# Last channel block of the 31-tap conformer convolution: tap products on the scalar engine, running sum on Pool

A Trainium2 kernel in raw Bass, reviewed for correctness before it was run.

## The reference

~~~python
import jax, jax.numpy as jnp
from jax import lax
import numpy as np
D_MODEL = 1024
BATCH = 1
SEQ = 512
DEPTH = 2
DEC_BATCH = 8
DEC_SEQ = 1
PAST_LEN = 4096
PAGE_SIZE = 128
CHUNK = 128
A_GROUPS = 4
D_A = D_MODEL // 2
A_GROUP_DIM = D_A // A_GROUPS
D_B = D_MODEL // 2
CONV_B_WIDTH = 3
D_C = D_MODEL // 2
CONV_C_WIDTH = 31
N_BRANCHES = 3
D_BR = D_MODEL // 2
D_IN = 2 * D_A + 3 * D_B + 2 * D_C + N_BRANCHES * D_MODEL
N_KEYS = 128
N_EXPERTS = N_KEYS * N_KEYS
PEER_HEADS = 8
PEER_TOPK = 16
D_KEY = 256
D_KEY_HALF = D_KEY // 2
PEER_BLOCK = 128
EPS = 1e-6
kernel_name = "gated_branch_chunkmlp_shortconv_conformer_peer_decode"
def rmsnorm(x, g):
    xf = x.astype(jnp.float32)
    y = xf * lax.rsqrt(jnp.mean(xf * xf, axis=-1, keepdims=True) + EPS)
    return (y * g.astype(jnp.float32)).astype(x.dtype)
def layernorm(x, g, b):
    xf = x.astype(jnp.float32)
    mu = jnp.mean(xf, axis=-1, keepdims=True)
    var = jnp.mean(jnp.square(xf - mu), axis=-1, keepdims=True)
    y = (xf - mu) * lax.rsqrt(var + EPS)
    return (y * g.astype(jnp.float32) + b.astype(jnp.float32)).astype(x.dtype)
def causal_dwconv(hist, z, w):
    width, ch = w.shape
    zz = jnp.concatenate([hist.astype(z.dtype), z], axis=1)
    y = lax.conv_general_dilated(zz, w[:, None, :].astype(z.dtype), window_strides=(1,), padding='VALID',
                                 dimension_numbers=('NWC', 'WIO', 'NWC'), feature_group_count=ch)
    return y, zz[:, -(width - 1):]
def chunk_spatial_gate(u, v, w_s, b_s):
    bsz, t, _ = v.shape
    pad = (-t) % CHUNK
    vp = jnp.pad(v, ((0, 0), (0, pad), (0, 0)))
    nc = vp.shape[1] // CHUNK
    vc = vp.reshape(bsz, nc, CHUNK, A_GROUPS, A_GROUP_DIM)
    mask = jnp.tril(jnp.ones((CHUNK, CHUNK), dtype=bool))
    w = jnp.where(mask[None], w_s, jnp.zeros_like(w_s)).astype(v.dtype)
    mixed = jnp.einsum('gts,bcsgd->bctgd', w, vc) + jnp.transpose(b_s).astype(v.dtype)[None, None, :, :, None]
    mixed = mixed.reshape(bsz, nc * CHUNK, D_A)[:, :t]
    return u * mixed
def peer(h, w_query, sub_keys, expert_u, expert_v):
    bsz, t, d = h.shape
    xf = h.reshape(bsz * t, d)
    n = xf.shape[0]
    pad = (-n) % PEER_BLOCK
    blocks = jnp.pad(xf, ((0, pad), (0, 0))).reshape(-1, PEER_BLOCK, d)
    def one_block(xb):
        q = (xb @ w_query).reshape(PEER_BLOCK, PEER_HEADS, 2, D_KEY_HALF)
        s = jnp.einsum('thpk,hpnk->thpn', q, sub_keys).astype(jnp.float32)
        s_top, i_top = lax.top_k(s, PEER_TOPK)
        cand = s_top[:, :, 0, :, None] + s_top[:, :, 1, None, :]
        cand_idx = i_top[:, :, 0, :, None] * N_KEYS + i_top[:, :, 1, None, :]
        cand = cand.reshape(PEER_BLOCK, PEER_HEADS, PEER_TOPK * PEER_TOPK)
        cand_idx = cand_idx.reshape(PEER_BLOCK, PEER_HEADS, PEER_TOPK * PEER_TOPK)
        best, pos = lax.top_k(cand, PEER_TOPK)
        idx = jnp.take_along_axis(cand_idx, pos, axis=-1)
        g = jax.nn.softmax(best, axis=-1)
        u = expert_u[idx]
        v = expert_v[idx]
        a = jax.nn.gelu(jnp.einsum('td,thkd->thk', xb, u))
        return jnp.einsum('thk,thkd->td', (g * a.astype(jnp.float32)).astype(v.dtype), v)
    out = lax.map(one_block, blocks).reshape(-1, d)[:n]
    return out.reshape(bsz, t, d).astype(h.dtype)
def trunk_layer(x, c, hist_b, hist_c, norm_g, ada_w, ada_b, w_in, ln_a_g, ln_a_b, w_spatial, b_spatial,
                conv_b_w, conv_c_w, conv_c_b, ln_c_g, ln_c_b, w_branch, w_out,
                peer_w_query, peer_sub_keys, peer_u, peer_v):
    bsz, t, d = x.shape
    mod = (jax.nn.silu(c) @ ada_w + ada_b)[:, None, :]
    shift1, scale1, gate1, shift2, scale2, gate2 = jnp.split(mod, 6, axis=-1)
    h = rmsnorm(x, norm_g[0]) * (1.0 + scale1) + shift1
    z = h @ w_in
    sizes = [D_A, D_A, D_B, D_B, D_B, D_C, D_C]
    cuts = [int(s) for s in np.cumsum(sizes)]
    ua, va, hb, bb, cb, ac, gc, zg = jnp.split(z, cuts, axis=-1)
    ua = jax.nn.gelu(ua)
    va = layernorm(jax.nn.gelu(va), ln_a_g, ln_a_b)
    ya = chunk_spatial_gate(ua, va, w_spatial, b_spatial)
    conv_in_b = cb * hb
    conv_out_b, new_hist_b = causal_dwconv(hist_b, conv_in_b, conv_b_w)
    yb = bb * conv_out_b
    glu = ac * jax.nn.sigmoid(gc)
    conv_out_c, new_hist_c = causal_dwconv(hist_c, glu, conv_c_w)
    yc = jax.nn.silu(layernorm(conv_out_c + conv_c_b, ln_c_g, ln_c_b))
    gates = jax.nn.sigmoid(zg).reshape(bsz, t, N_BRANCHES, d)
    merged = (gates[:, :, 0] * (ya @ w_branch[0]) + gates[:, :, 1] * (yb @ w_branch[1])
              + gates[:, :, 2] * (yc @ w_branch[2]))
    x = x + gate1 * (merged @ w_out)
    h2 = rmsnorm(x, norm_g[1]) * (1.0 + scale2) + shift2
    x = x + gate2 * peer(h2, peer_w_query, peer_sub_keys, peer_u, peer_v)
    return x, va, new_hist_b, new_hist_c
def setup_inputs(seed: int = 0) -> dict:
    key = jax.random.key(seed)
    ks = jax.random.split(key, 30)
    f32 = jnp.float32
    nrm = lambda k, shape, s: jax.random.normal(k, shape, f32) * s
    return {
        "x_prompt": nrm(ks[0], (BATCH, SEQ, D_MODEL), 1.0),
        "x_sample": nrm(ks[1], (DEC_BATCH, DEC_SEQ, D_MODEL), 1.0),
        "c_prompt": nrm(ks[2], (BATCH, D_MODEL), 1.0),
        "c_sample": nrm(ks[3], (DEC_BATCH, D_MODEL), 1.0),
        "state_conv_b": nrm(ks[4], (DEPTH, DEC_BATCH, CONV_B_WIDTH - 1, D_B), 0.5),
        "state_conv_c": nrm(ks[5], (DEPTH, DEC_BATCH, CONV_C_WIDTH - 1, D_C), 0.5),
        "norm_g": 1.0 + nrm(ks[6], (DEPTH, 2, D_MODEL), 0.1),
        "final_g": 1.0 + nrm(ks[7], (D_MODEL,), 0.1),
        "ada_w": nrm(ks[8], (DEPTH, D_MODEL, 6 * D_MODEL), 0.5 * D_MODEL ** -0.5),
        "ada_b": nrm(ks[9], (DEPTH, 6 * D_MODEL), 0.05),
        "w_in": nrm(ks[10], (DEPTH, D_MODEL, D_IN), D_MODEL ** -0.5),
        "ln_a_g": 1.0 + nrm(ks[11], (DEPTH, D_A), 0.1),
        "ln_a_b": nrm(ks[12], (DEPTH, D_A), 0.1),
        "w_spatial": nrm(ks[13], (DEPTH, A_GROUPS, CHUNK, CHUNK), CHUNK ** -0.5),
        "b_spatial": 1.0 + nrm(ks[14], (DEPTH, A_GROUPS, CHUNK), 0.1),
        "conv_b_w": nrm(ks[15], (DEPTH, CONV_B_WIDTH, D_B), CONV_B_WIDTH ** -0.5),
        "conv_c_w": nrm(ks[16], (DEPTH, CONV_C_WIDTH, D_C), CONV_C_WIDTH ** -0.5),
        "conv_c_b": nrm(ks[17], (DEPTH, D_C), 0.1),
        "ln_c_g": 1.0 + nrm(ks[18], (DEPTH, D_C), 0.1),
        "ln_c_b": nrm(ks[19], (DEPTH, D_C), 0.1),
        "w_branch": nrm(ks[20], (DEPTH, N_BRANCHES, D_BR, D_MODEL), D_BR ** -0.5),
        "w_out": nrm(ks[21], (DEPTH, D_MODEL, D_MODEL), D_MODEL ** -0.5),
        "peer_w_query": nrm(ks[22], (DEPTH, D_MODEL, PEER_HEADS * D_KEY), D_MODEL ** -0.5),
        "peer_sub_keys": nrm(ks[23], (DEPTH, PEER_HEADS, 2, N_KEYS, D_KEY_HALF), D_KEY_HALF ** -0.5),
        "peer_u": nrm(ks[24], (DEPTH, N_EXPERTS, D_MODEL), D_MODEL ** -0.5),
        "peer_v": nrm(ks[25], (DEPTH, N_EXPERTS, D_MODEL), PEER_HEADS ** -0.5),
    }
def reference(x_prompt, x_sample, c_prompt, c_sample, state_conv_b, state_conv_c,
              norm_g, final_g, ada_w, ada_b, w_in, ln_a_g, ln_a_b, w_spatial, b_spatial,
              conv_b_w, conv_c_w, conv_c_b, ln_c_g, ln_c_b, w_branch, w_out,
              peer_w_query, peer_sub_keys, peer_u, peer_v):
    bp = x_prompt.shape[0]
    xp, xs = x_prompt, x_sample
    zero_b = jnp.zeros((bp, CONV_B_WIDTH - 1, D_B), x_prompt.dtype)
    zero_c = jnp.zeros((bp, CONV_C_WIDTH - 1, D_C), x_prompt.dtype)
    v_s_list, hb_p_list, hb_s_list, hc_p_list, hc_s_list = [], [], [], [], []
    for l in range(DEPTH):
        lw = (norm_g[l], ada_w[l], ada_b[l], w_in[l], ln_a_g[l], ln_a_b[l], w_spatial[l], b_spatial[l],
              conv_b_w[l], conv_c_w[l], conv_c_b[l], ln_c_g[l], ln_c_b[l], w_branch[l], w_out[l],
              peer_w_query[l], peer_sub_keys[l], peer_u[l], peer_v[l])
        xp, _, hb_p, hc_p = trunk_layer(xp, c_prompt, zero_b, zero_c, *lw)
        xs, v_s, hb_s, hc_s = trunk_layer(xs, c_sample, state_conv_b[l], state_conv_c[l], *lw)
        v_s_list.append(v_s)
        hb_p_list.append(hb_p)
        hb_s_list.append(hb_s)
        hc_p_list.append(hc_p)
        hc_s_list.append(hc_s)
    y_prompt = rmsnorm(xp, final_g)
    y_sample = rmsnorm(xs, final_g)
    new_chunk_v_sample = jnp.stack(v_s_list)
    new_conv_b_prompt = jnp.stack(hb_p_list)
    new_conv_b_sample = jnp.stack(hb_s_list)
    new_conv_c_prompt = jnp.stack(hc_p_list)
    new_conv_c_sample = jnp.stack(hc_s_list)
    return (y_prompt, y_sample, new_chunk_v_sample, new_conv_b_prompt, new_conv_b_sample,
            new_conv_c_prompt, new_conv_c_sample)
_drawn_inputs = setup_inputs
def setup_inputs(seed=0):
    import zlib
    import numpy as np
    out = dict(_drawn_inputs(seed))
    spreads = {}
    factors = {'b_spatial': 2.833, 'ln_c_g': 2.865, 'ln_c_b': 3.403}
    for name, (base, spread) in spreads.items():
        noise = np.random.default_rng([zlib.crc32(name.encode()), seed]).standard_normal(out[name].shape)
        drawn = base * np.exp(spread * noise) if base else spread * noise
        out[name] = __import__('jax').numpy.asarray(drawn.astype(out[name].dtype))
    for name, factor in factors.items():
        out[name] = (out[name] * factor).astype(out[name].dtype)
    return out
~~~

## The kernel before

This version passed the check below.

Parts that the change does not touch are left out, as marked.

~~~python
from contextlib import ExitStack
import concourse.bass as bass
from concourse import mybir
F32 = mybir.dt.float32
F32R = mybir.dt.float32r
U32 = mybir.dt.uint32
ALU = mybir.AluOpType
ACT = mybir.ActivationFunctionType
AX_X = mybir.AxisListType.X
P = 128
D = 1024
KC = D // P
SEQ = 512
NS = 8
T = SEQ + NS
HT = T // 2
H1P = SEQ - HT
NC = 1 + NS
DEPTH = 2
BC = 4
WB, WC = 3, 31
EPS = 1e-6
NMOD = 6 * KC
HEADS, TOPK = 8, 16
HP = 2 * HEADS
NBLK = 128
ND = 392
GT = T - ND
RT_TOK, RT_N = 98, 4
ROUTED = RT_N + 1
PIECES = 11
GS = 7
GB = 28
GBN = ND // GB
NSUB = ND // GS
PICKS = HEADS * TOPK
ROWS = 5
NEG = -3.0e38
T_V, T_U, T_B, T_C, T_BB, T_BR, T_O, T_Q, T_EU, T_ED = 0, 4, 8, 16, 24, 28, 64, 72, 88, 216
NT = T_ED + NBLK
RAW_PER_SLOT = NT // 4
MIX, FIRST_UP = 5, HP // 4
MIXED = MIX * FIRST_UP
# ... lines 44 to 46 left out
BATCHES = NMOD // 4
FIRST_BATCHES = 2 * KC // 4
OWN_STEPS = (3, 3, 4, 5, *range(6, 14), *range(T_BB, T_BR), *range(T_BR, T_BR + 16))
GAP_1, GAP_2 = T_V + 1, T_O + KC
NEXT_STEPS = (*range(T_BR + 24, T_O + 2), GAP_2, GAP_2)
TILE_STEP = {4 * FIRST_BATCHES + n: (0, w) for n, w in enumerate(OWN_STEPS)}
# ... lines 53 to 56 left out
RAW_TILES = [g for g in sorted(TILE_STEP) if TILE_STEP[g][1] != GAP_1]
# ... lines 58 to 68 left out
M_BR, M_O, M_Q, M_EU, M_ED = 28, 76, 84, 100, 228
NM = M_ED + NBLK
G_BR, G_O, G_Q, G_EU, G_ED = 24, 72, 80, 96, 224
NG = G_ED // 2
G_FROM = FIRST_UP + ROUTED * PIECES
G_END = G_FROM + NSUB
def row_turns(l, k):
    return l * -(-(PICKS - k % ROWS) // ROWS) + (k // ROWS + 1)
FIRST_ADD, LAST_ADD = 8, 124
# ... lines 78 to 83 left out
BATCH = PICKS // 8
AHEAD = BATCH + BATCH // 2
PAR = {}
# ... lines 87 to 92 left out
NPAR = _at
# ... lines 94 to 109 left out
UPDATE_ORDER = (4, 5, 6, 7, 0, 1, 2, 3)
def build(nc, stream, x_t, c_t, final_g, ada_params, params, hist_b, hist_c, sub_keys,
          y_out, v_out, hb_p, hb_s, hc_p, hc_s):
    hidden_dram = nc.dram_tensor("hidden_dram", (P, NBLK, ND), F32).ap()
    gate_dram = nc.dram_tensor("gate_dram", (GBN // 2, P, NBLK // 4, 2, 4 * GB), F32).ap()
    hid_tok = nc.dram_tensor("hid_tok", (P, NBLK, GT), F32).ap()
# ... lines 116 to 118 left out
    with ExitStack() as ctx:
        def sb(stack, name, shape, dt=F32):
            return stack.enter_context(nc.sbuf_tensor(name, shape, dt))
        def sem(name):
            return ctx.enter_context(nc.semaphore(name))
# ... lines 124 to 149 left out
        samples_c = ExitStack()
        prod_c = sb(samples_c, "prod_c", [P, NS, WC])
        samples_c.close()
        trunk = ExitStack()
        sq = sb(trunk, "sq", [P, 2, T])
        rstd = sb(trunk, "rstd", [P, T])
        merged = sb(trunk, "merged", [P, KC, T])
        glu = sb(trunk, "glu", [P, BC, WC - 1 + SEQ])
        glu_s = sb(trunk, "glu_s", [P, BC, NS, WC])
        ys = sb(trunk, "ys", [P, 3, BC, T])
        taps = ExitStack()
        pool_tmp = sb(taps, "pool_tmp", [P, SEQ])
        mix_t = sb(taps, "mix_t", [P, SEQ])
        taps.close()
        centred = ExitStack()
        mean = sb(centred, "mean", [P, T])
# ... lines 166 to 244 left out
        pg = ctx.enter_context(nc.psum_tensor("pg", [P, 2, 2, 512], F32))
        pm = ctx.enter_context(nc.psum_tensor("pm", [P, 4, 512], F32))
        raw_in = [sem(f"raw_in{s}") for s in range(4)]
        cond_in, x_in, fin_in, ada_par_in = sem("cond_in"), sem("x_in"), sem("fin_in"), sem("ada_par_in")
        first_in = [sem(f"first_in{b}") for b in range(FIRST_BATCHES)]
        ada_in = [sem("ada_in0"), sem("ada_in1")]
        gap_in = sem("gap_in")
        par_in = sem("par_in")
        keys_in = sem("keys_in")
        consts = sem("consts")
        passed = sem("passed")
        silu_ready = sem("silu_ready")
        ada_used, ada_row_ready, ada_prod, mod_taken = (sem(n) for n in ("ada_used", "ada_row_ready", "ada_prod", "mod_taken"))
        sq_ready, sq_used = sem("sq_ready"), sem("sq_used")
        std_ready, nb_ready, hi_of_nb, a_part = (sem(n) for n in ("std_ready", "nb_ready", "hi_of_nb", "a_part"))
        hi_ready, lo_ready = sem("hi_ready"), sem("lo_ready")
        prod = sem("prod")
        pg_free = [sem("pg_free0"), sem("pg_free1")]
        v_prod, v_gelu, v_stats, v_std, v_ready = (sem(n) for n in ("v_prod", "v_gelu", "v_stats", "v_std", "v_ready"))
        trunk_init, mask_done = sem("trunk_init"), sem("mask_done")
        fac_ready, fac_used = sem("fac_ready"), sem("fac_used")
        u_ready = sem("u_ready")
        cin_ready, glu_ready = sem("cin_ready"), sem("glu_ready")
        vt_prod, vt_ready, mix_prod, mix_free = (sem(n) for n in ("vt_prod", "vt_ready", "mix_prod", "mix_free"))
        early_out, late_out = sem("early_out"), sem("late_out")
        conv_pool, conv_ready = sem("conv_pool"), sem("conv_ready")
        src_ready = sem("src_ready")
        yhi_ready, y_ready = sem("yhi_ready"), sem("y_ready")
        sig_ready, sig_used = sem("sig_ready"), sem("sig_used")
        c_sum, c_cent, c_sq, c_sqsum, c_std, c_norm = (sem(n) for n in ("c_sum", "c_cent", "c_sq", "c_sqsum", "c_std", "c_norm"))
        merged_ready, mhi_ready, merged_split = sem("merged_ready"), sem("mhi_ready"), sem("merged_split")
        x_mid, x_upd, x_smp = sem("x_mid"), sem("x_upd"), sem("x_smp")
        q_ready, s_prod, s_copied, s_used = (sem(n) for n in ("q_ready", "s_prod", "s_copied", "s_used"))
        e_in, e_out, picks_ready, rt_prod, rt_ready = (sem(n) for n in ("e_in", "e_out", "picks_ready", "rt_prod", "rt_ready"))
        hid_ready = sem("hid_ready")
        hid_out = [sem(f"hid_out{s}") for s in range(4)]
        one_ready, g_prod, g_free = (sem(n) for n in ("one_ready", "g_prod", "g_free"))
        g_out = [sem("g_out0"), sem("g_out1")]
        ghi_of_picks, one_lo_ready, gate_hi_taken = sem("ghi_of_picks"), sem("one_lo_ready"), sem("gate_hi_taken")
        at_ready = sem("at_ready")
        row_in = [sem(f"row_in{s}") for s in range(ROWS)]
        row_used = sem("row_used")
        elem_in = [sem(f"elem_in{q}") for q in range(PICKS // BATCH)]
        down_done, smp_prod = sem("down_done"), sem("smp_prod")
        down_in = [sem(f"down_in{b}") for b in range(3)]
        gated, ghi_ready, g_ready = sem("gated"), sem("ghi_ready"), sem("g_ready")
        y_fin, y_done = sem("y_fin"), sem("y_done")
        counts_from_one = [mod_taken, lo_ready, *pg_free, s_prod, s_copied, *hid_out, *g_out, g_free, rt_ready, rt_prod]
        counts_from_two = [g_prod]
        own_act, own_dve, own_pool = sem("own_act"), sem("own_dve"), sem("own_pool")
        def p_(name, rows=slice(0, P)):
            a, b = PAR[name]
            return par[rows, a:b]
# ... lines 298 to 315 left out
        first_tiles = [raw[:, :, :, :], *(t[:, 0:4 * KC * P].rearrange("p (s k m) -> p s k m", s=4, k=KC) for t in (
            merged[:, :, :].rearrange("p k t -> p (k t)"), ys[:, :, :, :].rearrange("p b c t -> p (b c t)"))), last_first[:, :, :, :]]
        gap_tiles = [t[:, 0:KC * P].rearrange("p (k m) -> p k m", k=KC) for z in range(2) for t in (
            hid_in01[:, z].rearrange("p j t -> p (j t)"), gate_in01[:, z].rearrange("p b x -> p (b x)"))]
# ... lines 320 to 323 left out
        PARTS = ((0, 0, HT, 0, HT), (1, 0, H1P, HT, SEQ))
# ... lines 325 to 373 left out
        def _(pool):
# ... lines 375 to 389 left out
            for l in range(DEPTH):
# ... lines 391 to 395 left out
                for c in range(BC):
                    pool.dma_start(glu_s[:, c, :, 0:WC - 1], hist_c[bass.ds(l, 1)].rearrange(
                        "o p c s w -> p (o c) s w")[:, c]).then_inc(par_in, 16)
                    pool.dma_start(cin_s[:, c, :, 0:WB - 1], hist_b[bass.ds(l, 1)].rearrange(
# ... lines 400 to 402 left out
                own.do(pool.memset(cin[:, :, 0:WB - 1], 0.0))
                own.do(pool.memset(glu[:, :, 0:WC - 1], 0.0))
                own.settle()
                pool.sem_inc(trunk_init, 1)
                pool.wait_ge(par_in, (l + 1) * (16 * (1 + 2 * BC)))
                pool.sem_inc(passed, 1)
                w_s = p_("w_s").rearrange("p (g t) -> p g t", g=BC)
                own.do(pool.affine_select(out=w_s, in_=w_s, compare_op=ALU.is_ge, fill=0.0, base=0,
                                          pattern=[[0, BC], [1, P]], channel_multiplier=-1))
                own.settle()
                pool.sem_inc(mask_done, 1)
                pool.wait_ge(v_ready, l + 1)
                pool.sem_inc(passed, 1)
                pool.dma_start(v_out[bass.ds(l, 1)].rearrange("o s d -> (o s) d"), v_tok[P - NS:P, 4, :]).then_inc(early_out, 16)
                pool.wait_ge(cin_ready, l + 1)
                pool.sem_inc(passed, 1)
                pool.dma_start(hb_p[bass.ds(l, 1)].rearrange("o p c w -> p (o c) w"), cin[:, :, SEQ:SEQ + WB - 1]).then_inc(early_out, 16)
                for c in range(BC):
                    pool.dma_start(hb_s[bass.ds(l, 1)].rearrange("o p c s w -> p (o c) s w")[:, c], cin_s[:, c, :, 1:WB]).then_inc(early_out, 16)
                pool.wait_ge(glu_ready, l + 1)
                pool.sem_inc(passed, 1)
                pool.dma_start(hc_p[bass.ds(l, 1)].rearrange("o p c w -> p (o c) w"), glu[:, :, SEQ:SEQ + WC - 1]).then_inc(late_out, 16)
                for c in range(BC):
                    pool.dma_start(hc_s[bass.ds(l, 1)].rearrange("o p c s w -> p (o c) s w")[:, c], glu_s[:, c, :, 1:WC]).then_inc(late_out, 16)
                c = BC - 1
                w_c = p_("conv_c").rearrange("p (c w) -> p c w", c=BC)
                own.link(pool.tensor_scalar(ys[:, 2, c, 0:SEQ], glu[:, c, 0:SEQ], w_c[:, c, 0:1],
                                            p_("conv_c_b")[:, c:c + 1], ALU.mult, ALU.add))
                for k in range(1, WC):
                    own.link(pool.tensor_scalar(pool_tmp[:, :], glu[:, c, k:k + SEQ], w_c[:, c, k:k + 1], None, ALU.mult))
                    own.link(pool.tensor_tensor(ys[:, 2, c, 0:SEQ], ys[:, 2, c, 0:SEQ], pool_tmp[:, :], ALU.add))
                pool.sem_inc(conv_pool, 1)
                own.restart()
                pool.wait_ge(a_part, (l + 1) * (2 * KC))
                pool.wait_ge(late_out, (l + 1) * (16 * (1 + BC)))
                pool.sem_inc(passed, 1)
                pool.dma_start(keys[:, :, :], sub_keys[bass.ds(l, 1)].rearrange("o p h n -> p (o h) n")).then_inc(keys_in, 16)
                def gather_row(k):
                    pool.wait_ge(row_used, l * PICKS + (k + 1))
                    pool.sem_inc(passed, 1)
                    pool.indirect_dma_start(rows[:, k % ROWS, :], None, rows_v, bass.IndirectOffsetOnAxis(ap=at_v[:, k:k + 1], axis=0)
                                            ).then_inc(row_in[k % ROWS], 16)
                def gather_hidden(k):
                    pool.indirect_dma_start(hid_pick[:, k:k + 1], None, hid_elems, bass.IndirectOffsetOnAxis(ap=at_e[:, k:k + 1], axis=0)
                                            ).then_inc(elem_in[k // BATCH], 16)
                def one_lo(n):
                    pool.wait_ge(one_ready, l * NSUB + (n + 1))
                    g = g_lo[:, n * GS:(n + 1) * GS].unsqueeze(2).to_broadcast([P, GS, P])
                    own.link(pool.tensor_tensor(one_j[:, n % 2, 1], one_j[:, n % 2, 1].bitcast(F32), g, ALU.mult))
                    pool.sem_inc(one_lo_ready, 1)
                pool.wait_ge(at_ready, l + 1)
                pool.sem_inc(passed, 1)
                for k in range(ROWS):
                    gather_row(k)
                for n in range(NSUB):
                    one_lo(n)
# ... lines 459 to 471 left out
        def _(act):
# ... lines 473 to 483 left out
            def square(l, base, n):
# ... lines 485 to 487 left out
                if l and base == 0:
                    act.wait_ge(x_upd, (l - 1) * KC + n + 1)
                    if n == 0:
                        act.wait_ge(x_smp, l)
                act.activation(sq[:, n % 2, :], x[:, k, :], ACT.Square).then_inc(sq_ready, 1)
            def std(l, base, scale):
                act.wait_ge(sq_used, l * (2 * KC) + (base + 1) * KC)
                for h in range(2):
                    act.activation(rstd[:, h * HT:(h + 1) * HT], pm[:, h, 0:HT], ACT.Sqrt, bias=eps_t[:, 0:1], scale=scale).then_inc(std_ready, 1)
            def prepare_roots():
                act.activation(root_of_one[:, 0:1], ones[:, 0:1], ACT.Sqrt)
# ... lines 499 to 517 left out
            def modulate(l, w):
                shift = 3 * KC * w
                nth = (l * 2 + w) * (KC + 1)
                def prompt(k, n):
                    act.wait_ge(nb_ready, nth + n)
                    act.activation(a_hi[:, k * T:k * T + SEQ], merged[:, k, 0:SEQ], ACT.Identity, bias=mod[:, shift + k, 0:1]
                                   ).then_inc(hi_of_nb, 1)
                prompt(0, 1)
# ... lines 526 to 534 left out
            for l in range(DEPTH):
# ... lines 536 to 572 left out
                act.wait_ge(v_stats, l + 1)
                own.link(act.activation(v_rstd[:, :], v_mv[:, :, 1], ACT.Sqrt, bias=eps_t[:, 0:1]))
                act.sem_inc(v_std, 1)
                for c in range(BC):
                    ada_before(l, T_U + c)
                    read_product(l, T_U + c + 1, c, lambda h, c=c: ys[:, 1, c, h * HT:(h + 1) * HT], ACT.Gelu_apprx_tanh)
                    split(l, 2, c)
                    ada_after(l, T_U + c)
# ... lines 581 to 586 left out
                    read_product(l, n + 1, 0, lambda h, c=c: fac[:, c % 2, h * HT:(h + 1) * HT], ACT.Copy)
                    act.sem_inc(fac_ready, 1)
                    split(l, 1, 8 + 2 * c)
                    ada_after(l, n)
                    ada_before(l, n + 1)
                    act.wait_ge(prod, l * NM + (n + 2))
                    split(l, 1, 8 + 2 * c + 1)
                    ada_after(l, n + 1)
                for c in range(BC):
                    n = T_C + 2 * c
                    ada_before(l, n)
                    ada_before(l, n + 1)
                    act.wait_ge(fac_used, l * 8 + (c + 3))
                    read_product(l, n + 1, 0, lambda h, c=c: fac[:, c % 2, h * HT:(h + 1) * HT], ACT.Sigmoid)
                    act.sem_inc(fac_ready, 1)
                    split(l, 1, 16 + 2 * c)
                    if c == 0:
                        act.wait_ge(vt_prod, l + 1)
                        for g in range(BC):
                            own.do(act.copy(vs_t[:, g, :], pm[:, 0, g * P + P - NS:g * P + P]))
                        own.settle()
                        act.sem_inc(vt_ready, 1)
                    act.wait_ge(prod, l * NM + (n + 2))
                    split(l, 1, 16 + 2 * c + 1)
                for c in range(BC):
                    ada_before(l, T_BB + c)
                    act.wait_ge(prod, l * NM + (T_BB + c + 1))
                    split(l, 7, c)
                    ada_after(l, T_BB + c)
                own.restart()
                act.wait_ge(early_out, (l + 1) * (16 * (2 + BC)))
                act.wait_ge(src_ready, l * 3 + 2)
                for b in range(3):
                    for step in range(12):
                        n = T_BR + 12 * b + step
                        ada_before(l, n)
                        is_gate = step < 4 or 6 <= step < 10
                        if is_gate:
                            d = step if step < 4 else step - 2
                            m = M_BR + 16 * b + (d if d < 4 else d + 4)
                            if b or d >= 4:
                                act.wait_ge(sig_used, l * 24 + (8 * b + d - 3))
                            read_product(l, m + 1, m, lambda h, d=d: sig[:, d % 4, h * HT:(h + 1) * HT], ACT.Sigmoid)
                            act.sem_inc(sig_ready, 1)
                        else:
                            q = (step - 4) if step < 6 else step - 8
                            m = M_BR + 16 * b + (4 + 2 * q if q < 2 else 8 + 2 * q)
                            act.wait_ge(prod, l * NM + (m + 2))
                        split(l, 0, n + 4)
                        ada_after(l, n)
                        if step == 2:
                            act.wait_ge(src_ready, l * 3 + (b + 1))
                            own.link(act.copy(y_hi[:, :, :], ys[:, b, :, :]))
                            act.sem_inc(yhi_ready, 1)
                        if b == 1 and step == 8:
                            act.wait_ge(c_cent, l + 1)
                            for c in range(BC):
                                if c >= 2:
                                    act.wait_ge(c_sqsum, l * BC + (c - 1))
                                own.link(act.activation(sq[:, c % 2, :], ys[:, 2, c, :], ACT.Square))
                                act.sem_inc(c_sq, 1)
                        if b == 1 and step == 10:
                            act.wait_ge(c_sqsum, (l + 1) * BC)
                            for h in range(2):
                                own.do(act.activation(rstd[:, h * HT:(h + 1) * HT], pm[:, 2 + h, 0:HT], ACT.Sqrt,
                                                      bias=eps_t[:, 0:1], scale=1.0 / 512))
                            own.settle()
                            act.sem_inc(c_std, 1)
                        if b == 1 and step == 11:
                            act.wait_ge(c_norm, l + 1)
                            for c in range(BC):
                                own.do(act.activation(ys[:, 2, c, :], ys[:, 2, c, :], ACT.Silu,
                                                      bias=p_("ln_c_b")[:, c:c + 1], scale=p_("ln_c_g")[:, c:c + 1]))
                            own.settle()
                            act.sem_inc(src_ready, 1)
# ... lines 662 to 785 left out
        def _(dve):
# ... lines 787 to 803 left out
            def norm(l, w):
# ... lines 805 to 810 left out
                def low(k):
                    dve.wait_ge(hi_of_nb, nth + (k + 2 if k else 1))
                    dve.scalar_tensor_tensor(out=a_lo[:, k * T:k * T + SEQ], in0=merged[:, k, 0:SEQ], scalar=mod[:, at + k, 0:1],
                                             in1=a_hi[:, k * T:k * T + SEQ].bitcast(F32), op0=ALU.add, op1=ALU.subtract).then_inc(a_part, 1)
                scaled(0)
                of_samples = merged[:, :, SEQ:T]
# ... lines 817 to 843 left out
            for l in range(DEPTH):
# ... lines 845 to 895 left out
                dve.sem_inc(cin_ready, 1)
                w_b = p_("conv_b").rearrange("p (c w) -> p c w", c=BC)
                def conv_b(c):
                    own.link(dve.tensor_scalar(ys[:, 0, c, 0:SEQ], cin[:, c, 0:SEQ], w_b[:, c, 0:1], None, ALU.mult))
                    for k in range(1, WB):
                        own.link(dve.scalar_tensor_tensor(out=ys[:, 0, c, 0:SEQ], in0=cin[:, c, k:k + SEQ], scalar=w_b[:, c, k:k + 1],
                                                          in1=ys[:, 0, c, 0:SEQ], op0=ALU.mult, op1=ALU.add))
                def conv_b_samples():
                    for c in range(BC):
                        own.do(tt(prod_s[:, c], cin_s[:, c], w_b[:, c, :].unsqueeze(1).to_broadcast([P, NS, WB]), ALU.mult))
                    own.settle()
                    for c in range(BC):
                        own.do(dve.tensor_reduce(ys[:, 0, c, SEQ:T], prod_s[:, c], AX_X, ALU.add))
                    own.settle()
                def mix(l, g, first):
                    dve.wait_ge(mix_prod, l * BC + (first + 1))
                    own.link(tt(mix_t[:, :].rearrange("p (c t) -> p c t", c=4), pm[:, g, :].rearrange("p (c t) -> p c t", c=4),
                                p_("b_s")[:, g * P:(g + 1) * P].unsqueeze(1).to_broadcast([P, 4, P]), ALU.add))
                    own.do(tt(ys[:, 1, g, 0:SEQ], mix_t[:, :], ys[:, 1, g, 0:SEQ], ALU.mult))
                    own.do(dve.tensor_scalar(tmp8[:, :], vs_t[:, g, :], p_("w_s00")[:, g:g + 1], p_("b_s")[:, g * P:g * P + 1],
                                             ALU.mult, ALU.add))
                    own.settle()
                    own.link(tt(ys[:, 1, g, SEQ:T], ys[:, 1, g, SEQ:T], tmp8[:, :], ALU.mult))
                dve.wait_ge(u_ready, l + 1)
                for c in range(BC):
                    n = T_C + 2 * c
                    split(l, n + 4, 0 if c % 2 == 0 else 2)
                    conv_b(c)
                    times_factor(l, n + 1, c, glu, glu_s, WC, 4 + c)
                    split(l, n + 5, 1 if c % 2 == 0 else 3)
                    if c == 1:
# ... lines 927 to 929 left out
                    else:
                        conv_b_samples()
                dve.sem_inc(glu_ready, 1)
                mix(l, 0, 3)
                w_c = p_("conv_c").rearrange("p (c w) -> p c w", c=BC)
                taps = [(c, k) for c in range(BC - 1) for k in range(WC)]
                def conv_c(n):
                    for c, k in [taps.pop(0) for _ in range(min(n, len(taps)))]:
                        if k == 0:
                            own.link(dve.tensor_scalar(ys[:, 2, c, 0:SEQ], glu[:, c, 0:SEQ], w_c[:, c, 0:1],
                                                       p_("conv_c_b")[:, c:c + 1], ALU.mult, ALU.add))
                        else:
                            own.link(dve.scalar_tensor_tensor(out=ys[:, 2, c, 0:SEQ], in0=glu[:, c, k:k + SEQ], scalar=w_c[:, c, k:k + 1],
                                                              in1=ys[:, 2, c, 0:SEQ], op0=ALU.mult, op1=ALU.add))
                def conv_c_samples(c):
                    own.link(tt(prod_c[:, :, :], glu_s[:, c], w_c[:, c, :].unsqueeze(1).to_broadcast([P, NS, WC]), ALU.mult))
                    own.link(dve.tensor_reduce(tmp8[:, :], prod_c[:, :, :], AX_X, ALU.add))
                    own.link(dve.tensor_scalar(ys[:, 2, c, SEQ:T], tmp8[:, :], p_("conv_c_b")[:, c:c + 1], None, ALU.add))
                for c in range(BC):
                    take(l, T_BB + c + 1)
                    ada_taken(l, T_BB + c)
                    for h in range(2):
                        s_ = slice(h * HT, (h + 1) * HT)
                        own.do(tt(ys[:, 0, c, s_], pg[:, c % 2, h, 0:HT], ys[:, 0, c, s_], ALU.mult))
                    release(c)
                    split(l, T_BB + 4 + c, c)
                    conv_c(3)
                dve.sem_inc(src_ready, 2)
                own.restart()
                def centre_c():
                    dve.wait_ge(c_sum, l + 1)
                    for h in range(2):
                        own.do(dve.tensor_scalar(mean[:, h * HT:(h + 1) * HT], pm[:, h, 0:HT], 1.0 / 512, None, ALU.mult))
                    own.settle()
                    for c in range(BC):
                        own.do(tt(ys[:, 2, c, :], ys[:, 2, c, :], mean[:, :], ALU.subtract))
                    own.settle()
                    dve.sem_inc(c_cent, 1)
                def normalise_c():
                    dve.wait_ge(c_std, l + 1)
                    own.link(dve.reciprocal(rstd[:, :], rstd[:, :]))
                    for c in range(BC):
                        own.do(tt(ys[:, 2, c, :], ys[:, 2, c, :], rstd[:, :], ALU.mult))
                    own.settle()
                    dve.sem_inc(c_norm, 1)
                dve.wait_ge(early_out, (l + 1) * (16 * (2 + BC)))
                for b in range(3):
                    for step in range(12):
                        n = T_BR + 12 * b + step
                        if not (step < 4 or 6 <= step < 10):
                            q = (step - 4) if step < 6 else step - 8
                            for d in (2 * q, 2 * q + 1):
                                m = M_BR + 16 * b + (4 + d if d < 4 else 8 + d)
                                dve.wait_ge(sig_ready, l * 24 + (8 * b + d + 1))
                                take(l, m + 1)
                                for h in range(2):
                                    s_ = slice(h * HT, (h + 1) * HT)
                                    own.do(tt(merged[:, d, s_] if b == 0 else sig[:, d % 4, s_], pg[:, m % 2, h, 0:HT],
                                              sig[:, d % 4, s_], ALU.mult))
                                release(m)
                                if b:
                                    own.link(tt(merged[:, d, :], merged[:, d, :], sig[:, d % 4, :], ALU.add))
                                dve.sem_inc(sig_used, 1)
                                if b == 2:
                                    dve.sem_inc(merged_ready, 1)
                        split(l, n + 4, step % 4)
                        ada_taken(l, n)
                        if step == 2:
                            dve.wait_ge(yhi_ready, l * 3 + (b + 1))
                            own.link(tt(y_lo[:, :, :], ys[:, b, :, :], y_hi[:, :, :].bitcast(F32), ALU.subtract))
                            dve.sem_inc(y_ready, 1)
                        if b == 0 or b == 1 and step < 4:
                            conv_c(5 + (step % 2))
                        if b == 1 and step == 4:
                            conv_c(99)
                            for c in range(BC):
                                conv_c_samples(c)
                            dve.wait_ge(conv_pool, l + 1)
                            dve.sem_inc(conv_ready, 1)
                        if b == 1 and step == 7:
                            centre_c()
                        if b == 1 and step == 11:
                            normalise_c()
                    own.restart()
                for k in range(KC):
                    dve.wait_ge(mhi_ready, l * KC + (k + 1))
                    own.link(tt(a_lo[:, k * T:(k + 1) * T], merged[:, k, :], a_hi[:, k * T:(k + 1) * T].bitcast(F32), ALU.subtract))
                dve.sem_inc(merged_split, 1)
                own.restart()
                for k in range(KC):
                    gate = mod[:, 2 * KC + k, :]
                    take(l, M_O + k + 1)
                    own.do(tt(tmp8[:, :], pg[:, k % 2, 1, H1P:HT], gate[:, 1:NC], ALU.mult))
                    for h, a, b_, ta, tb in PARTS:
                        own.do(dve.scalar_tensor_tensor(out=x[:, k, ta:tb], in0=pg[:, k % 2, h, a:b_], scalar=gate[:, 0:1],
                                                        in1=x[:, k, ta:tb], op0=ALU.mult, op1=ALU.add))
                    own.settle()
                    own.link(tt(x[:, k, SEQ:T], x[:, k, SEQ:T], tmp8[:, :], ALU.add))
                    release(k)
                    dve.sem_inc(x_mid, 1)
                    split(l, T_O + 4 + k, k % 4)
                    ada_taken(l, T_O + k)
# ... lines 1032 to 1038 left out
                def tops_of(l, i, s):
# ... lines 1040 to 1042 left out
                    for t, r in tiles:
                        own.do(dve.max(pick_v[r, s, t, 0:8], score[r, s % 2, t, :]))
                    own.settle()
                    for t, r in tiles:
# ... lines 1047 to 1050 left out
                    for t, r in tiles:
                        own.do(dve.max(pick_v[r, s, t, 8:16], score_r[r, t, :]))
                    own.settle()
                    for t, r in tiles:
# ... lines 1055 to 1072 left out
                def route_piece(t, k):
# ... lines 1074 to 1084 left out
                    if k == 0:
                        v = of_tile(top_v)
                        own.link(tt(cand[r].rearrange("p h (a b) -> p h a b", a=TOPK),
                                    v[:, :, 0, :].unsqueeze(3).to_broadcast(shape), v[:, :, 1, :].unsqueeze(2).to_broadcast(shape), ALU.add))
                    if k == 1:
                        each_head(lambda h: dve.max(best[r, h, 0:8], cand[r, h, :]))
                    if k == 2:
                        each_head(lambda h: dve.max_index(pos[r, h * TOPK:h * TOPK + 8], best[r, h, 0:8], cand[r, h, :]))
                    if k == 3:
                        each_head(lambda h: dve.match_replace(cand_r[r, h, :], best[r, h, 0:8], cand[r, h, :], NEG))
                    if k == 4:
                        each_head(lambda h: dve.max(best[r, h, 8:16], cand_r[r, h, :]))
                    if k == 5:
                        own.link(tt(expo[r], best[r], best[r, :, 0:1].to_broadcast([n, HEADS, TOPK]), ALU.subtract))
                        dve.sem_inc(e_in, 1)
                        each_head(lambda h: dve.max_index(pos[r, h * TOPK + 8:h * TOPK + 16], best[r, h, 8:16], cand_r[r, h, :]))
                    if k == 6:
                        own.do(dve.tensor_scalar(pos_h[r, 0], pos[r, :], 4, None, ALU.logical_shift_right))
                        own.do(dve.tensor_scalar(pos_h[r, 1], pos[r, :], 15, None, ALU.bitwise_and))
                        own.settle()
                        own.link(dve.tensor_copy(pos_f[r], pos_h[r]))
# ... lines 1106 to 1108 left out
                    if k in (7, 9):
# ... lines 1110 to 1113 left out
                        own.link(tt(e4, e4, of_tile(top_i)[:, :, z, :].unsqueeze(2).to_broadcast(shape), ALU.mult))
                        own.link(dve.tensor_reduce(picked[r, z, :], eq[r], AX_X, ALU.add))
                    if k == 10:
                        dve.wait_ge(e_out, l * ROUTED + (t + 1))
                        own.link(dve.tensor_reduce(esum[r], expo[r], AX_X, ALU.add))
                        own.link(dve.reciprocal(esum[r], esum[r]))
                        own.link(tt((picked[r, 2, :] if t else gate_tok[:, :]).rearrange("p (h k) -> p h k", h=HEADS), expo[r],
# ... lines 1121 to 1123 left out
                        else:
                            own.link(dve.scalar_tensor_tensor(out=at_f[:, :], in0=picked[:, 0, :], scalar=float(NBLK), in1=picked[:, 1, :],
                                                              op0=ALU.mult, op1=ALU.add))
                            own.link(dve.tensor_scalar(at_e[:, :], at_f[:, :], float(GT), own_row[:, 0:1], ALU.mult, ALU.add))
                            own.link(dve.tensor_scalar(at_f[:, :], picked[:, 1, :], float(P), base_v[:, 0:1], ALU.mult, ALU.add))
                            own.link(tt(at_v[:, :], at_f[:, :], picked[:, 0, :], ALU.add))
                            dve.sem_inc(at_ready, 1)
                iota_b = iota_f[:, :].unsqueeze(1).to_broadcast([P, GS, P])
# ... lines 1132 to 1155 left out
                def add_row(k):
                    v = rows[:, k % ROWS, :]
                    dve.wait_ge(row_in[k % ROWS], row_turns(l, k) * 16)
                    if k == 0:
                        dve.tensor_scalar(acc_tok[:, :], v, coef[:, 0:1], None, ALU.mult).then_inc(row_used, 1)
                    else:
                        dve.wait_ge(row_used, l * PICKS + k + ROWS)
                        dve.scalar_tensor_tensor(out=acc_tok[:, :], in0=v, scalar=coef[:, k:k + 1], in1=acc_tok[:, :],
                                                 op0=ALU.mult, op1=ALU.add).then_inc(row_used, 1)
                def weigh(q):
                    a = slice(q * BATCH, (q + 1) * BATCH)
# ... lines 1167 to 1206 left out
                for n, d in enumerate(UPDATE_ORDER):
                    dve.wait_ge(down_done, l * KC + n + 1)
                    dve.scalar_tensor_tensor(out=x[:, d, 0:SEQ], in0=bank(d)[:, 0:SEQ], scalar=mod[:, 5 * KC + d, 0:1],
                                             in1=x[:, d, 0:SEQ], op0=ALU.mult, op1=ALU.add).then_inc(x_upd, 1)
                    if n == 1:
                        dve.wait_ge(smp_prod, l + 1)
# ... lines 1213 to 1223 left out
        def _(pe):
# ... lines 1225 to 1282 left out
            for l in range(DEPTH):
# ... lines 1284 to 1347 left out
                mm.then_inc(mix_prod, 1)
                pe.wait_ge(glu_ready, l + 1)
                for s in range(4):
                    weights(l, T_BB + s)
# ... lines 1352 to 1354 left out
                for b in range(3):
                    for step in range(12):
# ... lines 1357 to 1376 left out
                        if b == 1 and step == 6:
                            pe.wait_ge(conv_ready, l + 1)
                            for c in range(BC):
                                for h in range(2):
# ... lines 1381 to 1512 left out
def _lay_out(i, np):
    L = DEPTH
# ... lines 1515 to 1565 left out
_OUTS = {
# ... lines 1567 to 1569 left out
def kernel(**inputs):
# ... lines 1571 to 1575 left out
    args = {k: nc.dram_tensor(k, a.shape, mybir.dt.from_np(a.dtype), kind="ExternalInput").ap() for k, a in arrays.items()}
    args |= {k: nc.dram_tensor(k, s, F32, kind="ExternalOutput").ap() for k, s in _OUTS.items()}
# ... lines 1578 to 1587 left out
~~~

## The change

The prompt convolution of the last channel block (`BC - 1`) ran wholly on Pool, two instructions per tap. The change has the scalar engine form each `w * glu` product, two taps per weight-tile step, into the two halves of the otherwise idle `sq` buffer, while Pool only adds them into `ys[:, 2, BC - 1, 0:SEQ]`. `tap_made` and `tap_added` form the two-slot handshake. The vector engine waits for all 30 adds before it raises `conv_ready`.

~~~diff
--- before.py
+++ after.py
@@ -266,9 +266,9 @@
         u_ready = sem("u_ready")
         cin_ready, glu_ready = sem("cin_ready"), sem("glu_ready")
         vt_prod, vt_ready, mix_prod, mix_free = (sem(n) for n in ("vt_prod", "vt_ready", "mix_prod", "mix_free"))
         early_out, late_out = sem("early_out"), sem("late_out")
-        conv_pool, conv_ready = sem("conv_pool"), sem("conv_ready")
+        conv_ready, tap_made, tap_added = sem("conv_ready"), sem("tap_made"), sem("tap_added")
         src_ready = sem("src_ready")
         yhi_ready, y_ready = sem("yhi_ready"), sem("y_ready")
         sig_ready, sig_used = sem("sig_ready"), sem("sig_used")
         c_sum, c_cent, c_sq, c_sqsum, c_std, c_norm = (sem(n) for n in ("c_sum", "c_cent", "c_sq", "c_sqsum", "c_std", "c_norm"))
@@ -423,16 +423,12 @@
                 pool.sem_inc(passed, 1)
                 pool.dma_start(hc_p[bass.ds(l, 1)].rearrange("o p c w -> p (o c) w"), glu[:, :, SEQ:SEQ + WC - 1]).then_inc(late_out, 16)
                 for c in range(BC):
                     pool.dma_start(hc_s[bass.ds(l, 1)].rearrange("o p c s w -> p (o c) s w")[:, c], glu_s[:, c, :, 1:WC]).then_inc(late_out, 16)
-                c = BC - 1
-                w_c = p_("conv_c").rearrange("p (c w) -> p c w", c=BC)
-                own.link(pool.tensor_scalar(ys[:, 2, c, 0:SEQ], glu[:, c, 0:SEQ], w_c[:, c, 0:1],
-                                            p_("conv_c_b")[:, c:c + 1], ALU.mult, ALU.add))
                 for k in range(1, WC):
-                    own.link(pool.tensor_scalar(pool_tmp[:, :], glu[:, c, k:k + SEQ], w_c[:, c, k:k + 1], None, ALU.mult))
-                    own.link(pool.tensor_tensor(ys[:, 2, c, 0:SEQ], ys[:, 2, c, 0:SEQ], pool_tmp[:, :], ALU.add))
-                pool.sem_inc(conv_pool, 1)
+                    pool.wait_ge(tap_made, l * WC + k + 1)
+                    own.link(pool.tensor_tensor(ys[:, 2, BC - 1, 0:SEQ], ys[:, 2, BC - 1, 0:SEQ], sq[:, k % 2, 0:SEQ], ALU.add))
+                    pool.sem_inc(tap_added, 1)
                 own.restart()
                 pool.wait_ge(a_part, (l + 1) * (2 * KC))
                 pool.wait_ge(late_out, (l + 1) * (16 * (1 + BC)))
                 pool.sem_inc(passed, 1)
@@ -607,13 +603,28 @@
                         own.settle()
                         act.sem_inc(vt_ready, 1)
                     act.wait_ge(prod, l * NM + (n + 2))
                     split(l, 1, 16 + 2 * c + 1)
+                w_last = p_("conv_c")[:, (BC - 1) * WC:BC * WC]
+                taps = list(range(WC))
+                def last_taps(n):
+                    for k in taps[0:n]:
+                        if k == 0:
+                            act.activation(ys[:, 2, BC - 1, 0:SEQ], glu[:, BC - 1, 0:SEQ], ACT.Identity,
+                                           bias=p_("conv_c_b")[:, BC - 1:BC], scale=w_last[:, 0:1]).then_inc(tap_made, 1)
+                            continue
+                        if l or k >= 3:
+                            act.wait_ge(tap_added, l * (WC - 1) + max(k - 2, 0))
+                        act.activation(sq[:, k % 2, 0:SEQ], glu[:, BC - 1, k:k + SEQ], ACT.Identity, scale=w_last[:, k:k + 1]
+                                       ).then_inc(tap_made, 1)
+                    del taps[0:n]
                 for c in range(BC):
                     ada_before(l, T_BB + c)
                     act.wait_ge(prod, l * NM + (T_BB + c + 1))
                     split(l, 7, c)
                     ada_after(l, T_BB + c)
+                    act.wait_ge(glu_ready, l + 1)
+                    last_taps(2)
                 own.restart()
                 act.wait_ge(early_out, (l + 1) * (16 * (2 + BC)))
                 act.wait_ge(src_ready, l * 3 + 2)
                 for b in range(3):
@@ -633,8 +644,9 @@
                             m = M_BR + 16 * b + (4 + 2 * q if q < 2 else 8 + 2 * q)
                             act.wait_ge(prod, l * NM + (m + 2))
                         split(l, 0, n + 4)
                         ada_after(l, n)
+                        last_taps(2)
                         if step == 2:
                             act.wait_ge(src_ready, l * 3 + (b + 1))
                             own.link(act.copy(y_hi[:, :, :], ys[:, b, :, :]))
                             act.sem_inc(yhi_ready, 1)
@@ -1003,9 +1015,9 @@
                         if b == 1 and step == 4:
                             conv_c(99)
                             for c in range(BC):
                                 conv_c_samples(c)
-                            dve.wait_ge(conv_pool, l + 1)
+                            dve.wait_ge(tap_added, (l + 1) * (WC - 1))
                             dve.sem_inc(conv_ready, 1)
                         if b == 1 and step == 7:
                             centre_c()
                         if b == 1 and step == 11:
~~~

## The check

The check is the build for the chip, then a run in the instruction-level simulator with its race detector on. The run must end, and the outputs must be finite and agree with the reference within bounds. The ways it can end:

A. it passes
B. a data race: two accesses to the same memory (SBUF, PSUM or DRAM) that nothing orders, a PSUM bank conflict among them
C. a semaphore race: a wait that different increments can meet, or an increment or clear that is not ordered with a wait and can change what the wait sees
D. deadlock or hang: instructions wait on each other for ever, whether the build finds the cycle, the simulator stops, or the run times out
E. NaN or inf turns up in an output or on the way
F. wrong values: finite, but they differ from the reference by more than the check allows
G. a read of memory that was never written or still holds another tile's data, or an access out of bounds
H. the build refuses the kernel: no space, an operand or instruction that the hardware rules do not allow, or a check of the builder such as low-precision accumulation
I. the chip stops the program with an error

## The review, before the run

**Handshake counts.** ACT increments `tap_made` 31 times per layer. Pool waits for `l * WC + k + 1`, so its first add (k=1) needs both tap 0 (the `ys` seed) and tap 1. Pool increments `tap_added` 30 times per layer. Tap k reuses the half of tap k-2 and waits for `l * (WC - 1) + max(k - 2, 0)`, which is exactly the add of tap k-2. In layer 1, taps 1 and 2 wait for 30, already reached. DVE waits for `(l + 1) * (WC - 1)`. Each semaphore has one incrementing engine, and the counts are right.

**Tap schedule.** Four `T_BB` steps emit taps 0 to 7. Twelve steps of b=0 emit taps 8 to 30, the last at step 11. No tap is left over, and the `w_last` and `taps` closures belong to the current layer.

**Deadlock.** ACT's new wait on `glu_ready` follows a wait on a `T_BB` product. PE already waits for `glu_ready` before those products, so no new cycle arises. Pool reaches its add loop without needing anything later from ACT. Tap 3 needs add 1, which needs only taps 0 and 1.

**Inputs of ACT.** `glu`, its zeroed left columns and `par` reach ACT through DVE's `glu_ready`. DVE's `conv_b` already used the memset columns of `cin` and the parameters before that point. Reloading `par` comes after Pool's adds, hence after ACT's reads.

**`ys[:, 2, 3, 0:SEQ]`.** ACT seeds it, Pool accumulates with `own.link`, and `conv_ready` follows the last add. `conv_c_samples(3)` writes only `SEQ:T`, which is disjoint.

**`sq` against its declared users.** ACT's `std` waits for `sq_used`, so PE has read the norm squares before tap 1. The later `ACT.Square` into `sq` waits for `c_cent`, which follows `conv_ready` and hence all adds. Both are safe.

**`sq` against what shares its address.** This place deserves the least trust. `prod_c = sb(samples_c, "prod_c", [P, NS, WC])` is allocated, `samples_c.close()` frees it, and the next allocation is `sq = sb(trunk, "sq", [P, 2, T])`. With stack allocation `prod_c` covers the first 8 × 31 = 248 floats of `sq[:, 0]`. That was harmless while `sq` was dead between the first norm and the `c_sq` squares. Now `sq[:, 0]` holds every even tap.

DVE writes `prod_c` in `conv_c_samples`, called for all four blocks at b=1 step 4:

`for c in range(BC): conv_c_samples(c)`
`dve.wait_ge(tap_added, (l + 1) * (WC - 1))`

The wait stands after the four writes. Tap 30 is even, so Pool's last add reads `sq[:, 0, 0:SEQ]`, including the 248 columns.

Earlier orderings do not cover it. DVE's `sig_ready` waits at b=1 step 4 place it after ACT's b=1 gates, hence after ACT wrote tap 30. ACT's largest wait on Pool is `tap_added` of `30 * l + 28`. Add 30 is announced only by the last `tap_added`, and DVE is the only engine that waits for it, too late. Before step 4 Pool signals nothing else after that add. In the old kernel Pool used `pool_tmp`, so the late wait was enough.

The simulated schedule may well run add 30 long before DVE gets there, leaving correct values. A detector that follows ordering still sees an unordered Pool read and DVE write of the same SBUF bytes. Moving the wait above the `conv_c_samples` loop would close it.

**Build and numerics.** Identity with a `[P, 1]` scale and bias is a legal ACTIVATE. Pool touches SBUF only, all fp32. The order of summation is unchanged. One more semaphore is used, and `pool_tmp` is now unused but harmless.

Chances: A 7%, B 86%, C 2%, D 2%, E 0.5%, F 1.5%, G 0.5%, H 0.5%, I 0%.

Forecast: B

## The result

The version failed with a data race.

~~~text
RaceCondition: Single-core race (core 0)
WRITE(prod_c) without proper synchronization with prior op READ(sq) which is Pool instruction #67, but this WRITE is only synchronized with Pool instructions through #65.
Prior Instruction I-775 :  PL TensorTensor wait:S[tap_made]>=31 out=[dt.float32@ys_set+5720:[[6240, 128], [1, 512]]] in=[dt.float32@ys_set+5720:[[6240, 128], [1, 512]], dt.float32@sq_set:[[1040, 128], [1, 512]]] op=AluOpType.add  update:S[own_pool]++1
Current Instruction I-10654 : DVE TensorTensor out=[dt.float32@prod_c_set:[[248, 128], [1, 248]]] in=[dt.float32@glu_s_set:[[992, 128], [1, 248]], dt.float32@par_set+2064:[[2200, 128], [0, 8], [1, 31]]] op=AluOpType.mult  update:S[own_dve]++1
~~~

## The repair

A later version passed the same check. Against the failing version:

~~~diff
--- before.py
+++ after.py
@@ -1008,21 +1008,21 @@
                         ada_taken(l, n)
                         if step == 2:
                             dve.wait_ge(yhi_ready, l * 3 + (b + 1))
                             own.link(tt(y_lo[:, :, :], ys[:, b, :, :], y_hi[:, :, :].bitcast(F32), ALU.subtract))
                             dve.sem_inc(y_ready, 1)
                         if b == 0 or b == 1 and step < 4:
                             conv_c(5 + (step % 2))
                         if b == 1 and step == 4:
                             conv_c(99)
+                            dve.wait_ge(tap_added, (l + 1) * (WC - 1))
                             for c in range(BC):
                                 conv_c_samples(c)
-                            dve.wait_ge(tap_added, (l + 1) * (WC - 1))
                             dve.sem_inc(conv_ready, 1)
                         if b == 1 and step == 7:
                             centre_c()
                         if b == 1 and step == 11:
                             normalise_c()
                     own.restart()
                 for k in range(KC):
                     dve.wait_ge(mhi_ready, l * KC + (k + 1))
                     own.link(tt(a_lo[:, k * T:(k + 1) * T], merged[:, k, :], a_hi[:, k * T:(k + 1) * T].bitcast(F32), ALU.subtract))
~~~

## Why

**The shared address.** `prod_c = sb(samples_c, "prod_c", [P, NS, WC])` is allocated, and `samples_c.close()` frees it. The next allocation is `sq = sb(trunk, "sq", [P, 2, T])`. `prod_c` is 8 × 31 = 248 floats per partition, so by allocation order it covers the start of `sq[:, 0]`. The tool confirms that the two overlap by reporting a write of `prod_c` against a read of `sq`.

Before the change Pool kept its tap products in `pool_tmp`. The change puts them in `sq[:, k % 2, 0:SEQ]`, so every even tap from tap 2 on lies in the half whose start `prod_c` overlays (tap 0 goes straight to `ys`).

**The two accesses.** The prior instruction waits for `tap_made` ≥ 31. Pool's wait value is `l * WC + k + 1`, which equals 31 only for l=0, k=30, since layer 1 starts at 33. This is the last add of layer 0. Tap 30 is even, and the read is at `sq_set` with no offset. Its output `ys_set+5720` is 2 × 4 × 520 + 3 × 520, the start of `ys[:, 2, 3]`.

The current instruction is DVE's multiply into `prod_c`. Its `glu_s_set` operand has no offset, so it is the product of `conv_c_samples(0)`, first in the loop at b=1 step 4.

**The missing order.** In the failing code the four `conv_c_samples` calls come first, and `dve.wait_ge(tap_added, (l + 1) * (WC - 1))` comes after them. Of the waits printed, it is the first on DVE that covers add 30.

By the waits printed, what DVE knows of the adds before that comes through ACT. ACT emits taps 0 to 7 in the four `T_BB` steps and taps 8 to 30 in b=0, tap 30 at step 11. Before tap 30 it waits for `max(30 - 2, 0)` = 28 adds. DVE's `sig_ready` waits in b=1 inherit that, and stop at add 28.

The tool calls the read Pool instruction #67 and says that DVE is synchronised through #65. A gap of two matches add 30 against add 28. The numbering of Pool instructions is not shown, so this match is an inference.

`conv_c(99)` puts no DVE work in front of the loop: by b=1 step 4 the 93 taps have already been popped (12 + 66 + 22 is more than 93), so `conv_c(99)` has nothing left to issue.

**The repair.** It moves the same wait above the `conv_c_samples` loop. Thirty increments per layer are one after each add, so at `(l + 1) * 30` every read of `sq` by Pool's adds in that layer is done before DVE writes `prod_c`. This is a real cure, not a silencing: the read and the write are now ordered.

`dve.sem_inc(conv_ready, 1)` still follows the wait, so PE still sees the finished `ys[:, 2, 3, 0:SEQ]`. No wait cycle is added, because Pool's add loop waits on no other engine than ACT, and ACT emits the last tap in b=0. Nothing else in the repair's hunk is changed.

**Not settled.** The message covers layer 0 only. The same lines run in layer 1, where the same gap would stand, but the tool's message reports one race. Nothing shows whether the race would have altered a value in the simulator in layer 1. Giving `prod_c` its own space would remove the overlap itself; that was not run.

## On a chip

The hazard is real on a chip: Trainium's overview page calls unsynchronised concurrent access to the same memory by independent engines a real hazard. If DVE reached `prod_c` before Pool finished its last add, that add could take sample products in place of some of tap 30's values, and `ys[:, 2, 3]` could be silently wrong. Whether the timing ever brings this about is not shown.

## The review in hindsight

The review named the fault and the letter. The deciding step was to read the allocation stacks: after finding `sq` safe against its declared users, it asked what else lives at that address and found `samples_c.close()` just before the allocation of `sq`.

It then placed the wait in code order after the writes and noted that tap 30 is even. It bounded what DVE could know through ACT at `30 * l + 28`. The tool's #67 against #65 has the same gap of two, though the numbering itself is not shown. The fix it suggested is the one in the repair.

Two of its statements are too wide, without harm to the argument: tap 0 goes to `ys`, not to `sq[:, 0]`, and DVE is not the only engine that waits for add 30, since ACT waits for layer 0's add 30 at tap 1 of layer 1. The remark that a schedule may run add 30 long before DVE gets there was offered as a possibility and stays unmeasured.

## What to carry to other kernels

When a change gives new work to an idle buffer, check every tensor that shares its address through closed allocation scopes, not only the uses under its own name. A wait placed to publish a result may stand too late to protect an overlaid scratch buffer written just before it. For a two-slot handshake, work out the last trip: the producer's waits stop two short of the end, so a third engine that is ordered only through the producer knows nothing of the last two trips; check what orders it after them before it touches the space.
